# A change to a kernel

A Trainium2 kernel in raw Bass. Each change is traced through the code before it is run; then its result is given, and at the end why.

## The inputs

From the reference program:

~~~python
D_MODEL = 1024
BATCH = 1
SEQ = 512
DEPTH = 1
CHUNK = 64
N_META = 16
LN_EPS = 1e-5
RMS_EPS = 1e-6
HG_HEADS = 8
HG_DK = 128
HG_DV = D_MODEL // HG_HEADS
HG_K_WIDTH = HG_HEADS * HG_DK
HG_V_WIDTH = HG_HEADS * HG_DV
LRU_WIDTH = D_MODEL
LRU_BLOCKS = 8
LRU_BLOCK = LRU_WIDTH // LRU_BLOCKS
CONV_W = 4
LRU_C = 8.0
SPLIT_SIZES = (HG_K_WIDTH, HG_K_WIDTH, HG_V_WIDTH, HG_V_WIDTH, LRU_WIDTH, LRU_WIDTH, D_MODEL, D_MODEL)
IN_COLS = 2 * HG_K_WIDTH + 2 * HG_V_WIDTH + 2 * LRU_WIDTH + 2 * D_MODEL
N_EXPERTS = 64
TOP_K = 6
D_EXPERT = 256
D_SHARED = 256
ROUTED_SCALE = 2.5
EXPERT_BLOCK = 128
DEEPNORM_ALPHA = (2.0 * DEPTH) ** 0.25
DEEPNORM_BETA = (8.0 * DEPTH) ** -0.25
kernel_name = 'hybrid_hgrn2_rglru_moe_block'
~~~

The reference program's inputs, by name, type and shape:

~~~text
x: float32 [1, 512, 1024]
meta_tokens: float32 [16, 1024]
ln_in_g: float32 [1024]
ln_in_b: float32 [1024]
w_in: float32 [1, 1024, 8192]
b_in: float32 [1, 8192]
hg_lb_logits: float32 [2, 1024]
hg_norm_g: float32 [1, 128]
conv_w: float32 [1, 4, 1024]
conv_b: float32 [1, 1024]
lru_wa: float32 [1, 8, 128, 128]
lru_ba: float32 [1, 1024]
lru_wx: float32 [1, 8, 128, 128]
lru_bx: float32 [1, 1024]
lru_lambda: float32 [1, 1024]
w_out: float32 [1, 1024, 1024]
ln1_g: float32 [1, 1024]
ln1_b: float32 [1, 1024]
router_w: float32 [1, 1024, 64]
router_bias: float32 [1, 64]
we_gate: float32 [1, 64, 1024, 256]
we_up: float32 [1, 64, 1024, 256]
we_down: float32 [1, 64, 256, 1024]
ws_gate: float32 [1, 1024, 256]
ws_up: float32 [1, 1024, 256]
ws_down: float32 [1, 256, 1024]
ln2_g: float32 [1, 1024]
ln2_b: float32 [1, 1024]
~~~

## The kernel

This version passes the check below. Parts that the changes do not touch are left out, as marked.

~~~python
from contextlib import ExitStack
import numpy as np
import concourse.bass as bass
from concourse import mybir
P = 128
D = 1024
KB = D // P
META = 16
T = 512
TA = META + T
TT = T // P
# ... lines 12 to 18 stand in the diff
NCH = T // CHUNK
CONV_W = 4
E = 64
# ... lines 22 to 26 left out
QUAD = 4
QUADS_MAX = ITEMS // QUAD
CHUNK_W = 2048
CHUNKS = 3
RAW = 6
FAR = 4096.0
ALPHA = 2.0 ** 0.25
# ... lines 34 to 42 stand in the diff
F32R = mybir.dt.float32r
BF16 = mybir.dt.bfloat16
I32 = mybir.dt.int32
AX = mybir.AxisListType.X
class Steps:
    def __init__(self, eng, sem, base=0):
        self.eng, self.sem, self.base, self.n = eng, sem, base, 0
    def __call__(self, ins):
        self.n += 1
        ins.then_inc(self.sem, 1)
        self.eng.wait_ge(self.sem, self.base + self.n)
    def add(self, ins):
        self.n += 1
        ins.then_inc(self.sem, 1)
    def sync(self):
        self.eng.wait_ge(self.sem, self.base + self.n)
def program(nc, a, out, stop=9, dbg=None):
    with ExitStack() as whole:
        sems = {}
        def sem(name):
            if name not in sems:
                sems[name] = whole.enter_context(nc.semaphore(name))
            return sems[name]
        top = [(nc.sbuf_base + 63) // 64 * 64]
        def sb(name, shape, dt=F32, at=None):
            size = int(np.prod(shape[1:])) * (2 if dt == BF16 else 4)
            if at is None:
                at = top[0]
                top[0] += (size + 63) // 64 * 64
                assert top[0] <= nc.sbuf_usable_end, (name, top[0])
            return nc.alloc_sbuf_tensor_at(name, shape, dt, offset=at)
        pair = [whole.enter_context(nc.psum_tensor(f"pair{i}", [P, 1024], F32)) for i in range(4)]
        banks = [pair[i // 2][:, (i % 2) * 512:(i % 2) * 512 + 512] for i in range(8)]
        mem = {}
        mem["ident"] = sb("ident", [P, P])
        mem["ones"] = sb("ones", [P, P])
        mem["acc"] = sb("acc", [P, TT, D])
        raw_at = top[0]
# ... lines 81 to 91 stand in the diff
        mem["weight_of"] = sb("weight_of", [P, ITEMS, TT, 3], BF16)
        mem["expert_of"] = sb("expert_of", [1, ITEMS], I32)
# ... lines 94 to 99 stand in the diff
        top[0] = phase
        experts(nc, a, sem, sb, banks, pair, mem, stop, dbg)
        if stop <= 4:
            dump(nc, sem, dbg, mem["acc"][:, :, :])
# ... lines 104 to 146 stand in the diff
                sp.dma_start(xin[:, t], a["x"][t * P:(t + 1) * P]).then_inc(x_here[t], 16)
            sp.dma_start(xin[0:META, TT], a["meta"]).then_inc(x_here[TT], 16)
            sp.dma_start(ident[:], a["ident"]).then_inc(consts, 16)
# ... lines 150 to 156 stand in the diff
        def _(v):
            st = Steps(v, sem("dve_step"))
            st.add(v.memset(ones[:], 1.0))
            for t in range(TT + 1):
# ... lines 161 to 164 left out
                st(v.bn_aggr(mv[0:n, t], stats[0:n, t]))
                v.tensor_scalar(rs[0:n, t, 0:1], mv[0:n, t, 1:2], LN_EPS, None, ALU.add).then_inc(var_ready, 1)
            for t in range(TT + 1):
# ... lines 168 to 183 stand in the diff
            for t in range(TT + 1):
# ... lines 185 to 199 stand in the diff
                                    ident[0:META, 0:META])
# ... lines 201 to 216 stand in the diff
        derived = sb("derived", [P, HEADS, 4])
        own = [sb(f"own{s}", [P, 4]) for s in range(2)]
        sig_f = sb_low("sig_f", [P, TA])
        f = sb_low("f", [P, TA])
        kk = sb_low("kk", [P, TA])
        b = sb_low("b", [P, TA])
# ... lines 223 to 230 stand in the diff
        kTm = sb("kTm", [META, P])
        vt = sb("vt", [P, TT, P])
        vm = sb("vm", [META, P])
# ... lines 234 to 239 stand in the diff
        xc = sb("xc", [P, TA])
        rr = sb("rr", [P, TA])
        ii = sb("ii", [P, TA])
# ... lines 243 to 249 left out
        BF_, BQ_, BV_, BX_ = banks[0], banks[1], banks[2], banks[3]
        B4, B7 = banks[6], banks[7]
        B5, B6 = banks[4], banks[5]
# ... lines 253 to 269 stand in the diff
                pe.sem_inc(sem(name), 1)
            with pe.Fori(0, HEADS // 2) as r:
                for s in range(2):
# ... lines 273 to 309 stand in the diff
                    for t in range(TT):
                        pe.transpose(B4[:, t * P:(t + 1) * P], k_st[:, META + t * P:META + (t + 1) * P], ident[:])
                    pe.wait_ge(sem("x_taken"), j + 1)
                    pe.transpose(B7[0:META, 256:384], k_st[:, 0:META], ident[:]).then_inc(pe_sem["kt_done"], 1)
                    pe.wait_ge(sem("q_taken"), j + 1)
                    project(BQ_, GL).then_inc(pe_sem["l_done"], 1)
                    pe.wait_ge(sem("xc_ready"), j + 1)
                    pe.wait_ge(sem(f"lw_here_{s}"), 16 * r + 16)
# ... lines 318 to 322 left out
                    last.then_inc(pe_sem["ri_done"], 1)
# ... lines 324 to 330 left out
                    last.then_inc(pe_sem["sc_done"], 1)
                    pe.wait_ge(sem("ri_taken"), j + 2)
                    pe.matmul(B7[:, 384:512], kTm[:], vm[:], start=True, stop=True)
                    for c in range(NCH - 1):
                        t, h0 = c // 2, CHUNK * (c % 2)
# ... lines 336 to 342 stand in the diff
                    for c in range(NCH):
                        t, h0 = c // 2, CHUNK * (c % 2)
                        o = (B4, B6)[c % 2][:, t * CHUNK:(t + 1) * CHUNK]
                        pe.matmul(o, vt[h0:h0 + CHUNK, t], sc[h0:h0 + CHUNK, t], start=True, stop=False)
                        last = pe.matmul(o, S[:, c], q_st[:, c * CHUNK:(c + 1) * CHUNK], start=False, stop=True)
                    last.then_inc(pe_sem["out_done"], 1)
                    pe.wait_ge(sem("x_taken"), j + 1)
                    project(BX_, GLRU).then_inc(pe_sem["lru_done"], 1)
                    pe.wait_ge(sem("o2_ready"), j + 1)
                    pe.matmul(B5[:, 0:T], ones[:], o2[:], start=True, stop=True).then_inc(pe_sem["rms_done"], 1)
        @block.scalar
        def _(act):
# ... lines 355 to 357 left out
            act.activation(derived[:, :, 0], derived[:, :, 1], ACT.Sigmoid).then_inc(sem("elam_ready"), 1)
            with act.Fori(0, HEADS // 2) as r:
                for s in range(2):
                    j = 2 * r + s
                    c = lambda n: par[s][:, n:n + 1]
                    act.wait_ge(sem(f"par_here_{s}"), 32 * r + 32)
# ... lines 364 to 379 stand in the diff
                    for i in range(NSUB):
                        n = SUB * (i + 1)
                        act.activation(k_in[:, i, :, 0:n], k_in[:, i, :, 0:n], ACT.Exp)
# ... lines 383 to 393 stand in the diff
                    act.activation(ii[:, 0:META], B7[:, 48:64], ACT.Sigmoid, bias=c(C_BI))
                    act.activation(ii[:, META:TA], B6[:, 0:T], ACT.Sigmoid, bias=c(C_BI)).then_inc(sem("ri_taken"), 1)
                    act.wait_ge(sem("ri_taken"), j + 2)
                    act.wait_ge(sem("gelu_arg"), j + 1)
                    act.activation(gt[:], gt[:], ACT.Sigmoid, scale=GELU_B).then_inc(sem("gelu_sig"), 1)
                    act.activation(la[:], rr[:], ACT.Exp, scale=own[s][:, 2:3])
# ... lines 400 to 410 stand in the diff
                    act.activation(rms[:], B5[:, 0:T], ACT.Sqrt, bias=eps[:], scale=1.0 / P).then_inc(sem("rms_ready"), 1)
        @block.vector
        def _(v):
            N = 42
            st0 = Steps(v, sem("dve2_step"))
# ... lines 416 to 418 left out
            v.wait_ge(sem("all_cols_here"), 16)
# ... lines 420 to 423 left out
            v.sem_inc(sem("lam_ready"), 1)
# ... lines 425 to 432 left out
            for n in (11, 9, 7, 5, 3, 1):
                st0(v.tensor_tensor(ac, ac, s2, ALU.mult))
                st0(v.tensor_scalar(ac, ac, 2.0 / n, None, ALU.add))
            st0(v.tensor_tensor(ac, ac, t_, ALU.mult))
# ... lines 437 to 442 stand in the diff
                    st = Steps(v, sem("dve2_step"), N * j + st0.n)
                    c = lambda n: par[s][:, n:n + 1]
                    v.wait_ge(sem(f"par_here_{s}"), 32 * r + 32)
                    st(v.tensor_copy(own[s][:], derived[:, bass.ds(j, 1)].rearrange("p a n -> p (a n)")))
# ... lines 447 to 463 stand in the diff
                        st.add(v.tensor_tensor(k_in[:, i, :, 0:n], mid[:, :, i].broadcast_to([P, NCH, n]),
# ... lines 465 to 481 stand in the diff
                    kc = chunked(kk[:, META:TA])
                    for i in range(NSUB):
                        n = SUB * (i + 1)
# ... lines 485 to 490 stand in the diff
                    st(v.tensor_tensor(gt[:], gx[:], gx[:], ALU.mult))
                    st(v.tensor_scalar(gt[:], gt[:], GELU_A, 1.0, ALU.mult, ALU.add))
                    v.tensor_tensor(gt[:], gt[:], gx[:], ALU.mult).then_inc(sem("gelu_arg"), 1)
                    v.wait_ge(pe_sem["sc_done"], j + 1)
# ... lines 495 to 497 left out
                    v.wait_ge(pe_sem["kv_done"], j + 1)
                    st(v.tensor_copy(S[:, 0], B7[:, 384:512]))
                    for n in range(1, NCH):
                        ins = v.scalar_tensor_tensor(S[:, n], S[:, n - 1], eb[:, n * CHUNK - 1:n * CHUNK],
# ... lines 502 to 504 left out
                        else:
                            ins.then_inc(sem("S_ready"), 1)
# ... lines 507 to 524 left out
                                                  ALU.mult, ALU.mult))
                    v.wait_ge(sem("o_taken"), j + 2)
# ... lines 527 to 535 stand in the diff
    src = a["w_gate_up"][expert, :, c] if c < 2 else a["w_down"][expert]
    return sp.dma_start(raw[:, slot], src).then_inc(sem(f"raw_here_{slot}"), 16)
# ... lines 538 to 544 stand in the diff
    rw = sb("rw", [P, KB, E])
    rbias = sb("rbias", [P, E])
# ... lines 547 to 550 left out
    mv = sb("mv1", [P, TT, 2])
    rs = sb("rs1", [P, TT, 2])
    before = sb("before", [P, P])
    before2 = sb("before2", [P, P])
    onehot = sb("onehot", [P, ITEMS])
    steps64 = sb("steps64", [P, 12])
    steps4 = sb("steps4", [P, 12])
# ... lines 558 to 569 stand in the diff
                         (steps64, "steps64"), (steps4, "steps4"), (e_col, "e_col"), (iota, "iota"),
                         (onehot, "onehot")):
                src = a[n].broadcast_to([P, E]) if n == "router_bias" else a[n]
                sp.dma_start(t[:], src).then_inc(sem("route_here"), 16)
            sp.dma_start(ws_gu[:], a["ws_gate_up"]).then_inc(sem("shared_here"), 16)
            sp.dma_start(ws_dn[:], a["ws_down"]).then_inc(sem("shared_here"), 16)
            for n in range(RAW - 2):
                load_chunk(sp, a, raw, sem, n, n // CHUNKS, n % CHUNKS)
        @block.tensor
        def _(pe):
            for t in range(TT):
# ... lines 581 to 591 stand in the diff
                if t >= 2:
                    pe.wait_ge(sem("h1T_taken"), t - 1)
# ... lines 594 to 597 left out
        def _(v):
            st = Steps(v, sem("ln1_step"))
            v.wait_ge(sem("ln1_here"), 32)
            def normed(t):
# ... lines 602 to 605 left out
                v.tensor_tensor(acc[:, t], acc[:, t], b1[:], ALU.add).then_inc(sem("h1_ready"), 1)
# ... lines 607 to 610 left out
            for t in range(TT):
# ... lines 612 to 618 left out
                v.tensor_scalar(rs[:, t, 0:1], mv[:, t, 1:2], LN_EPS, None, ALU.add).then_inc(sem("var1_ready"), 1)
# ... lines 620 to 624 left out
        def _(act):
            for t in range(TT):
                act.wait_ge(sem("var1_ready"), t + 1)
                act.activation(rs[:, t, 1:2], rs[:, t, 0:1], ACT.Sqrt).then_inc(sem("std1_ready"), 1)
                act.wait_ge(sem("h1_ready"), t + 1)
                act.activation(x_hi[:, t], acc[:, t].rearrange("p (q k) -> p k q", k=KB), ACT.Copy)\
                   .then_inc(sem("x_hi_ready"), 1)
                act.wait_ge(sem("h1T_done"), t + 1)
                act.activation(h1T[:, :, t * P:(t + 1) * P], pair[2 + t % 2][:, :].rearrange("p (k c) -> p k c", k=KB),
                               ACT.Copy).then_inc(sem("h1T_taken"), 1)
# ... lines 635 to 643 left out
    pw = sb("pw", [P, TT, 2 * E])
# ... lines 645 to 653 left out
    with nc.Block() as block:
        R, PO, W_, SM = banks[0], banks[1], banks[6], banks[7]
        @block.sync
        def _(sp):
            for n in range(RAW - 2, RAW):
                load_chunk(sp, a, raw, sem, n, n // CHUNKS, n % CHUNKS)
        @block.tensor
        def _(pe):
# ... lines 662 to 712 left out
        def _(act):
            act.wait_ge(sem("logits_done"), 1)
            act.activation(sc[:].rearrange("p t e -> p (t e)"), R[:, 0:TT * E], ACT.Sigmoid).then_inc(sem("scores_ready"), 1)
            for j in range(2):
                act.wait_ge(sem("shared_up_done"), j + 1)
                act.activation(aT[:, j], banks[2 + j][:, :], ACT.Silu).then_inc(sem("silu_ready"), 1)
            act.wait_ge(sem("pwT_done"), 1)
            act.activation(pwT[:].rearrange("p t c -> p (t c)"), PO[:, :], ACT.Copy).then_inc(sem("pwT_ready"), 1)
        @block.vector
        def _(v):
# ... lines 723 to 788 left out
def experts(nc, a, sem, sb, banks, pair, mem, stop, dbg):
    ident, acc, raw, iota = (mem[n] for n in ("ident", "acc", "raw", "iota"))
# ... lines 791 to 799 left out
    ST = [sb(f"ST{n}", [P, TT, P], F32R) for n in range(QUAD)]
# ... lines 801 to 809 left out
    with nc.Block() as block:
        @block.sync
        def _(sp):
# ... lines 813 to 831 left out
        def _(pe):
# ... lines 833 to 844 left out
                    last.then_inc(sem("x_done"), 1)
# ... lines 846 to 881 left out
            def slots_turned(q):
                pe.wait_ge(sem("S_built"), q + 1)
                pe.wait_ge(sem("sum_free"), 2 * TT * q + 2 * TT + 2)
                for u in range(QUAD):
                    for t in range(TT):
                        at = (u % 2) * 512 + t * P
# ... lines 888 to 932 left out
        def _(act):
            def split_hi(q, u, c):
                act.activation(split[c][:, 0], here(act, q, u, c), ACT.Copy).then_inc(sem(f"hi{c}_ready"), 1)
# ... lines 936 to 941 left out
                    act.wait_ge(sem("x_done"), KB * r + k + 1)
# ... lines 943 to 946 left out
            with act.Fori(0, quads(act)) as q:
                for u in range(QUAD):
# ... lines 949 to 954 left out
                    if u == 1:
                        act.wait_ge(sem("st_done"), q + 1)
                        for m in range(2):
                            ins = act.activation(ST[m][:].rearrange("p t c -> p (t c)"),
# ... lines 959 to 968 left out
        def split_lo(eng, q, u, c, cols, name):
            eng.wait_ge(sem(f"hi{c}_ready"), QUAD * q + u + 1)
            n = CHUNKS * u + c
            eng.tensor_tensor(split[c][:, 1, cols], raw[:, n % RAW, cols], split[c][:, 0, cols].bitcast(F32),
                              ALU.subtract).then_inc(sem(name), 1)
        @block.vector
        def _(v):
            def build(r):
                at = slot_of[:, bass.ds(QUAD * r, QUAD)].rearrange("p u t -> p t u")\
# ... lines 978 to 985 left out
                    v.wait_ge(sem("x_done"), KB * r + k + 1)
# ... lines 987 to 1003 left out
            with v.Fori(0, n_quads) as q:
                for u in range(QUAD):
# ... lines 1006 to 1012 left out
                    if u == 1:
# ... lines 1014 to 1016 left out
                        for m in range(2):
                            ins = v.tensor_copy(ST[2 + m][:].rearrange("p t c -> p (t c)"),
# ... lines 1019 to 1037 left out
        def _(pool):
            def lo(q, u, c):
                split_lo(pool, q, u, c, slice(LD, CHUNK_W), f"lo{c}_pool")
            def copies(r):
                for m in range(2):
                    ins = pool.tensor_copy(Sb[:, :, :, m], Sr[:].bitcast(F32))
# ... lines 1044 to 1048 left out
            for n in range(QUAD):
                pool.memset(y[n][:].bitcast(F32), 0.0)
                ins = pool.memset(ST[n][:].bitcast(F32), 0.0)
# ... lines 1052 to 1062 left out
def output_norm(nc, a, sem, sb, mem, out):
    acc = mem["acc"]
# ... lines 1065 to 1067 left out
    mv = sb("mv2", [P, TT, 2])
    rs = sb("rs2", [P, TT, 2])
    with nc.Block() as block:
        @block.sync
        def _(sp):
            sp.dma_start(g2[:], a["norm_rows"][4:5].broadcast_to([P, D])).then_inc(sem("ln2_here"), 16)
            sp.dma_start(b2[:], a["norm_rows"][5:6].broadcast_to([P, D])).then_inc(sem("ln2_here"), 16)
            for t in range(TT):
                sp.wait_ge(sem("out_ready"), t + 1)
                sp.dma_start(out[t * P:(t + 1) * P], acc[:, t]).then_inc(sem("stored"), 16)
            sp.wait_ge(sem("stored"), 16 * TT)
        @block.scalar
        def _(act):
            for t in range(TT):
                act.wait_ge(sem("var2_ready"), t + 1)
                act.activation(rs[:, t, 1:2], rs[:, t, 0:1], ACT.Sqrt).then_inc(sem("std2_ready"), 1)
        @block.vector
        def _(v):
            st = Steps(v, sem("ln2_step"))
            def stats_of(t):
                st(v.bn_stats(stats[:, t, 0], acc[:, t, 0:512]))
                st(v.bn_stats(stats[:, t, 1], acc[:, t, 512:1024]))
                st(v.bn_aggr(mv[:, t], stats[:, t]))
                v.tensor_scalar(rs[:, t, 0:1], mv[:, t, 1:2], LN_EPS, None, ALU.add).then_inc(sem("var2_ready"), 1)
            stats_of(0)
            for t in range(TT):
                if t + 1 < TT:
                    stats_of(t + 1)
                v.wait_ge(sem("std2_ready"), t + 1)
                st(v.reciprocal(rs[:, t, 0:1], rs[:, t, 1:2]))
                st(v.tensor_scalar(acc[:, t], acc[:, t], mv[:, t, 0:1], rs[:, t, 0:1], ALU.subtract, ALU.mult))
                v.wait_ge(sem("ln2_here"), 32)
                st(v.tensor_tensor(acc[:, t], acc[:, t], g2[:], ALU.mult))
                v.tensor_tensor(acc[:, t], acc[:, t], b2[:], ALU.add).then_inc(sem("out_ready"), 1)
def dump(nc, sem, dbg, ap):
    with nc.Block() as block:
        @block.sync
        def _(sp):
            sp.dma_start(dbg, ap).then_inc(sem("dumped"), 16)
            sp.wait_ge(sem("dumped"), 16)
def layout(i):
    w = {}
# ... lines 1110 to 1124 stand in the diff
    w["ident"] = np.eye(P, dtype=np.float32)
    s, t = np.arange(P)[:, None] % CHUNK, np.arange(CHUNK)[None]
    w["cmask"] = (s <= t).astype(np.float32)
    r = np.ones((P, TA), np.float32)
# ... lines 1129 to 1135 stand in the diff
    w["ws_down"] = i["ws_down"][0].reshape(2, P, D).transpose(1, 0, 2)
    w["w_gate_up"] = np.concatenate([i["we_gate"][0], i["we_up"][0]], axis=2).reshape(E, P, 2, CHUNK_W)
# ... lines 1138 to 1159 left out
~~~

## The check

Each version is built for the chip and then run in the instruction-level simulator with its race detector on. The run must end, and the outputs must be finite and agree with the reference within bounds. A version can fail by a data race, a semaphore race, a deadlock, NaN or inf, wrong values, a read of memory that it has not written, or a refusal by the build. The simulator fills memory that was never written with NaN and refuses most reads of bytes that still belong to an earlier tile. The race detector takes semaphore waits and drains, with what follows from them, as order. Queue order serves between TensorE's matmuls and transposes, except in the row-tile case below; on another engine it does not order a compute instruction's write after an earlier compute instruction's read, whatever the distance. It also counts as data races, when nothing orders them, two engines on one PSUM bank and 32-partition quadrant, reads included; two matmuls from different row tiles of one tiling mode into one bank and quadrant; and two Pool instructions in which different Q7 cores both read or both write the same 16 partitions, the cores being counted from each operand's start partition. A wait on an engine's compute instruction covers its earlier compute instructions. Most reads of SBUF or PSUM bytes last written under another tensor's name are refused, padding included.

## Change 1, to the kernel above

~~~diff
--- before.py
+++ after.py
@@ -12,7 +12,9 @@
 HEADS = 8
 GROUPS = 8
 GQ, GF, GV, GO, GX, GL, GHG, GLRU = range(8)
-W_ORDER = (GF, GQ, GV, GX, GO, GL, GHG, GLRU)
+PAIRS = GROUPS // 2
+PARTS = 4
+W_ORDER = (GF, GV, GQ, GX, GO, GL, GHG, GLRU)
 CHUNK = 64
 SUB = 16
 NSUB = CHUNK // SUB
@@ -34,9 +36,9 @@
 LN_EPS, RMS_EPS = 1e-5, 1e-6
 ROUTED_SCALE = 2.5
 GELU_A, GELU_B = 0.044715, 2.0 * 0.7978845608028654
-(C_BQ, C_BF, C_BG, C_BX, C_BL, C_BHG, C_BLRU, C_NG, C_W0, C_W1, C_W2, C_W3, C_CB, C_BA,
- C_BI) = range(15)
-NCOL = 15
+(C_BQ, C_BF, C_BV, C_BG, C_BX, C_BL, C_BHG, C_BLRU, C_NG, C_W0, C_W1, C_W2, C_W3, C_CB, C_BA,
+ C_BI) = range(16)
+NCOL = 16
 ALU = mybir.AluOpType
 ACT = mybir.ActivationFunctionType
 F32 = mybir.dt.float32
@@ -81,11 +83,6 @@
         mem["raw"] = sb("raw", [P, RAW, CHUNK_W])
         mem["merged"] = sb("merged", [P, HEADS, T], at=raw_at + (RAW - 2) * CHUNK_W * 4)
         persist = top[0]
-        top[0] = raw_at
-        front(nc, a, sem, sb, banks, mem, stop, dbg, top)
-        if stop <= 2:
-            return
-        top[0] = persist
         mem["x_hi"] = sb("x_hi", [P, TT, KB, P], F32R)
         mem["x_lo"] = sb("x_lo", [P, TT, KB, P], F32R)
         mem["slot_of"] = sb("slot_of", [P, ITEMS + QUAD, TT])
@@ -94,6 +91,12 @@
         mem["quads"] = sb("quads", [1, 1], I32)
         mem["iota"] = sb("iota", [P, SLOTS])
         phase = top[0]
+        mem["w_raw"] = sb("w_raw", [P, PAIRS, 2, D])
+        after_w = top[0]
+        front(nc, a, sem, sb, banks, mem, stop, dbg, top, raw_at, persist, phase, after_w)
+        if stop <= 2:
+            return
+        top[0] = after_w
         out_and_route(nc, a, sem, sb, banks, pair, mem, stop, dbg)
         if stop <= 3:
             return
@@ -104,43 +107,53 @@
             return
         top[0] = phase
         output_norm(nc, a, sem, sb, mem, out)
-def front(nc, a, sem, sb, banks, mem, stop, dbg, top):
-    ident, ones, h_res, merged = mem["ident"], mem["ones"], mem["acc"], mem["merged"]
-    low = [top[0]]
-    top[0] += RAW * CHUNK_W * 4
+def front(nc, a, sem, sb, banks, mem, stop, dbg, top, raw_at, persist, phase, after_w):
+    ident, ones, acc, merged, w_raw = (mem[n] for n in ("ident", "ones", "acc", "merged", "w_raw"))
+    low, low_end = [raw_at], raw_at + (RAW - 2) * CHUNK_W * 4
     def sb_low(name, shape):
         at = low[0]
         low[0] += int(np.prod(shape[1:])) * 4
-        assert low[0] <= top_low
+        assert low[0] <= low_end
         return sb(name, shape, at=at)
-    top_low = low[0] + (RAW - 2) * CHUNK_W * 4
-    hT = sb("hT", [P, KB, TA])
-    w = [sb(f"w{s}", [P, GROUPS, KB, P]) for s in range(2)]
+    top[0] = persist
+    hT = [sb(f"hT{n}", [P, KB, T], F32R) for n in range(2)]
+    hTm = sb("hTm", [P, KB, META])
     par = [sb(f"par{s}", [P, NCOL]) for s in range(2)]
     lw = [sb(f"lw{s}", [P, 2, P]) for s in range(2)]
-    vb = [sb(f"vb{s}", [1, P]) for s in range(2)]
     cols = sb("cols", [P, 2, KB])
     cmask = sb("cmask", [P, CHUNK])
+    assert top[0] <= phase
+    top[0] = after_w
+    w = sb("w_parts", [P, PARTS, 2, D], F32R)
     reset = sb("reset", [P, TA])
-    def load_head(sp, j, s):
-        for n in range(0, GROUPS, 2):
-            sp.dma_start(w[s][:, n:n + 2], a["w_in"][j, :, n:n + 2]).then_inc(sem(f"w_here_{n // 2}_{s}"), 16)
-            if n == 0:
-                sp.dma_start(par[s][:], a["head_cols"][j]).then_inc(sem(f"par_here_{s}"), 16)
-                sp.dma_start(vb[s][:], a["v_bias"][j]).then_inc(sem(f"par_here_{s}"), 16)
-                sp.dma_start(lw[s][:], a["lru_w"][j]).then_inc(sem(f"lw_here_{s}"), 16)
+    g_row = sb("g_row", [P, D], at=low_end + 4 * T * 4)
+    b_row = sb("b_row", [P, D], at=low_end + 6 * T * 4)
+    def load_params(sp, j, s):
+        sp.dma_start(par[s][:], a["head_cols"][j]).then_inc(sem(f"par_here_{s}"), 16)
+        sp.dma_start(lw[s][:], a["lru_w"][j]).then_inc(sem(f"lw_here_{s}"), 16)
+    def load_pair(sp, j, m):
+        sp.dma_start(w_raw[:, m], a["w_in"][j, :, m]).then_inc(sem(f"w_here_{m}"), 16)
+    def split_hi(act, j, n):
+        act.wait_ge(sem(f"w_here_{n // 2}"), 16 * j + 16)
+        act.activation(w[:, n % PARTS, 0], w_raw[:, n // 2, n % 2], ACT.Copy).then_inc(sem("w_hi_ready"), 1)
+    def split_lo(pool, j, n):
+        pool.wait_ge(sem("w_hi_ready"), GROUPS * j + n + 1)
+        pool.tensor_tensor(w[:, n % PARTS, 1], w_raw[:, n // 2, n % 2], w[:, n % PARTS, 0].bitcast(F32),
+                           ALU.subtract).then_inc(sem("w_lo_ready"), 1)
+    def residual(eng, st, t):
+        st(eng.tensor_tensor(acc[:, t], acc[:, t], g_row[:], ALU.mult))
+        st(eng.tensor_tensor(acc[:, t], acc[:, t], b_row[:], ALU.add))
     both = top[0]
     with nc.Block() as block:
         xin = sb("xin", [P, TT + 1, D])
         stats = sb("stats", [P, TT + 1, 2, 6])
         mv = sb("mv", [P, TT + 1, 2])
         rs = sb("rs", [P, TT + 1, 2])
-        g_row = sb("g_row", [P, D])
-        b_row = sb("b_row", [P, D])
+        h = [sb_low(f"h{n}", [P, T]) for n in range(4)]
         x_here = [sem(f"x_here{t}") for t in range(TT + 1)]
         consts, rows_here = sem("consts_here"), sem("rows_here")
         var_ready, std_ready, xn_ready = sem("var_ready"), sem("std_ready"), sem("xn_ready")
-        tr_ready, tr_taken = sem("tr_ready"), sem("tr_taken")
+        tr_ready = sem("tr_ready")
         @block.sync
         def _(sp):
             for t in range(TT):
@@ -150,7 +163,10 @@
             sp.dma_start(cols[:, 0:2], a["norm_cols"]).then_inc(consts, 16)
             sp.dma_start(cmask[:], a["cmask"]).then_inc(consts, 16)
             sp.dma_start(reset[:], a["reset"]).then_inc(consts, 16)
-            load_head(sp, 0, 0)
+            load_pair(sp, 0, 0)
+            load_params(sp, 0, 0)
+            for m in range(1, PAIRS):
+                load_pair(sp, 0, m)
             sp.dma_start(g_row[:], a["norm_rows"][0:1].broadcast_to([P, D])).then_inc(rows_here, 16)
             sp.dma_start(b_row[:], a["norm_rows"][1:2].broadcast_to([P, D])).then_inc(rows_here, 16)
         @block.vector
@@ -168,16 +184,17 @@
                 n = P if t < TT else META
                 v.wait_ge(std_ready, t + 1)
                 st(v.reciprocal(rs[0:n, t, 0:1], rs[0:n, t, 1:2]))
-                v.tensor_scalar(xin[0:n, t], xin[0:n, t], mv[0:n, t, 0:1], rs[0:n, t, 0:1],
+                v.tensor_scalar(acc[:, t] if t < TT else xin[0:n, t], xin[0:n, t], mv[0:n, t, 0:1], rs[0:n, t, 0:1],
                                 ALU.subtract, ALU.mult).then_inc(xn_ready, 1)
             v.wait_ge(consts, 64)
             for k in range(KB):
-                v.wait_ge(tr_ready, k + 1)
-                v.tensor_scalar(hT[:, k, META:TA], banks[k % 4][:, 0:T], cols[:, 0, k:k + 1],
-                                cols[:, 1, k:k + 1], ALU.mult, ALU.add).then_inc(tr_taken, 1)
+                v.wait_ge(sem("h_ready"), k + 1)
+                st(v.tensor_copy(hT[0][:, k], h[k % 4][:]))
+                v.tensor_tensor(hT[1][:, k], h[k % 4][:], hT[0][:, k].bitcast(F32), ALU.subtract)\
+                 .then_inc(sem("h_split"), 1)
             v.wait_ge(tr_ready, KB + 1)
             for k in range(KB):
-                v.tensor_scalar(hT[:, k, 0:META], banks[4][:, k * META:(k + 1) * META], cols[:, 0, k:k + 1],
+                v.tensor_scalar(hTm[:, k], banks[4][:, k * META:(k + 1) * META], cols[:, 0, k:k + 1],
                                 cols[:, 1, k:k + 1], ALU.mult, ALU.add)
         @block.scalar
         def _(act):
@@ -185,15 +202,24 @@
                 n = P if t < TT else META
                 act.wait_ge(var_ready, t + 1)
                 act.activation(rs[0:n, t, 1:2], rs[0:n, t, 0:1], ACT.Sqrt).then_inc(std_ready, 1)
+            act.wait_ge(consts, 64)
+            for k in range(KB):
+                act.wait_ge(tr_ready, k + 1)
+                if k >= 4:
+                    act.wait_ge(sem("h_split"), k - 3)
+                act.activation(h[k % 4][:], banks[k % 4][:, 0:T], ACT.Identity, scale=cols[:, 0, k:k + 1],
+                               bias=cols[:, 1, k:k + 1]).then_inc(sem("h_ready"), 1)
+                if k % 2:
+                    split_hi(act, 0, k // 2)
         @block.tensor
         def _(pe):
             pe.wait_ge(consts, 64)
             pe.wait_ge(xn_ready, TT + 1)
             for k in range(KB):
                 if k >= 4:
-                    pe.wait_ge(tr_taken, k - 3)
+                    pe.wait_ge(sem("h_ready"), k - 3)
                 for t in range(TT):
-                    last = pe.transpose(banks[k % 4][:, t * P:(t + 1) * P], xin[:, t, k::KB], ident[:])
+                    last = pe.transpose(banks[k % 4][:, t * P:(t + 1) * P], acc[:, t, k::KB], ident[:])
                 last.then_inc(tr_ready, 1)
             for k in range(KB):
                 last = pe.transpose(banks[4][:, k * META:(k + 1) * META], xin[0:META, TT, k::KB],
@@ -201,16 +227,13 @@
             last.then_inc(tr_ready, 1)
         @block.gpsimd
         def _(pool):
-            gst = Steps(pool, sem("pool_step"))
-            pool.wait_ge(rows_here, 32)
-            for t in range(TT):
-                pool.wait_ge(xn_ready, t + 1)
-                gst(pool.tensor_tensor(h_res[:, t], xin[:, t], g_row[:], ALU.mult))
-                gst(pool.tensor_tensor(h_res[:, t], h_res[:, t], b_row[:], ALU.add))
+            for n in range(PARTS):
+                split_lo(pool, 0, n)
     if stop <= 1:
-        dump(nc, sem, dbg, hT[:, :, :])
+        dump(nc, sem, dbg, acc[:, :, :])
         return
     top[0] = both
+    low[0] = raw_at
     with nc.Block() as block:
         all_cols = sb("all_cols", [P, 3, HEADS])
         lam = sb("lam", [P, 6, HEADS])
@@ -223,8 +246,8 @@
         q = sb_low("q", [P, T])
         eq = sb_low("eq", [P, T])
         eb = sb_low("eb", [P, T])
-        q_in = sb("q_in", [P, T])
-        q_st = sb("q_st", [P, T])
+        q_in = sb_low("q_in", [P, T])
+        q_st = sb_low("q_st", [P, T])
         k_in = sb_low("k_in", [P, NSUB, NCH, CHUNK])
         k_st = sb("k_st", [P, TA])
         kT = sb("kT", [P, TT, P])
@@ -234,6 +257,8 @@
         sc = sb("sc", [P, TT, CHUNK])
         S = sb_low("S", [P, NCH, P])
         o2 = sb("o2", [P, T])
+        vT = o2
+        vTm = sb("vTm", [P, META])
         rms = sb("rms", [P, T])
         y = sb("y", [P, T])
         xr = sb("xr", [P, CONV_W - 1 + TA])
@@ -253,17 +278,26 @@
         halves = lambda t: t[:, :].rearrange("p (t h s) -> p t h s", t=TT, h=2)
         of_half = lambda bank: bank[:, 0:TT * CHUNK].rearrange("p (t s) -> p t s", t=TT)
         chunked = lambda t: t.rearrange("p (c s) -> p c s", c=NCH)
-        per_head = ("f_done q_done v_done x_done o_done l_done hg_done lru_done kt_done ri_done sc_done "
+        per_head = ("f_done q_done v_done vt_done x_done o_done l_done hg_done lru_done kt_done ri_done sc_done "
                     "kv_done out_done rms_done").split()
         pe_sem = {n: sem("pe_" + n) for n in per_head}
         @block.sync
         def _(sp):
             sp.dma_start(all_cols[:], a["all_cols"]).then_inc(sem("all_cols_here"), 16)
-            load_head(sp, 1, 1)
+            def load_head(j, s, params=True):
+                for m in range(PAIRS):
+                    sp.wait_ge(sem("w_lo_ready"), GROUPS * (j - 1) + 2 * m + 2)
+                    if m < 2:
+                        sp.wait_ge(pe_sem[("v_done", "x_done")[m]], j)
+                    load_pair(sp, j, m)
+                    if m == 0 and params:
+                        load_params(sp, j, s)
+            load_head(1, 1)
             with sp.Fori(1, HEADS // 2) as r:
                 for s in range(2):
                     sp.wait_ge(sem("merged_done"), 2 * r + s - 1)
-                    load_head(sp, 2 * r + s, s)
+                    load_head(2 * r + s, s)
+            load_head(HEADS, 0, False)
         @block.tensor
         def _(pe):
             for name in ("o_taken", "ri_taken", "l_taken", "hg_taken", "lru_taken"):
@@ -273,37 +307,31 @@
                     j = 2 * r + s
                     def project(bank, g, meta_at=None, after=None):
                         n = W_ORDER.index(g)
-                        pe.wait_ge(sem(f"w_here_{n // 2}_{s}"), 16 * r + 16)
+                        pe.wait_ge(sem("w_lo_ready"), GROUPS * j + n + 1)
                         for k in range(KB):
-                            last = pe.matmul(bank[:, 0:T], w[s][:, n, k], hT[:, k, META:TA],
-                                             start=(k == 0), stop=(k == KB - 1))
+                            for m, (pw, ph) in enumerate(((0, 0), (0, 1), (1, 0))):
+                                last = pe.matmul(bank[:, 0:T], w[:, n % PARTS, pw, k * P:(k + 1) * P], hT[ph][:, k],
+                                                 start=(k == 0 and m == 0), stop=(k == KB - 1 and m == 2))
                         if meta_at is not None:
                             if after:
                                 pe.wait_ge(sem(after), j + 1)
                             for k in range(KB):
-                                last = pe.matmul(B7[:, meta_at:meta_at + META], w[s][:, n, k],
-                                                 hT[:, k, 0:META], start=(k == 0), stop=(k == KB - 1))
+                                last = pe.matmul(B7[:, meta_at:meta_at + META], w_raw[:, n // 2, n % 2, k * P:(k + 1) * P],
+                                                 hTm[:, k], start=(k == 0), stop=(k == KB - 1))
                         return last
                     pe.wait_ge(sem("o_taken"), j + 1)
                     pe.wait_ge(sem("ri_taken"), j + 1)
                     project(BF_, GF, 0).then_inc(pe_sem["f_done"], 1)
+                    pe.wait_ge(sem("hg_taken"), j + 1)
+                    project(BV_, GV, 64, "f_taken").then_inc(pe_sem["v_done"], 1)
                     pe.wait_ge(sem("l_taken"), j + 1)
                     project(BQ_, GQ).then_inc(pe_sem["q_done"], 1)
-                    pe.wait_ge(sem("hg_taken"), j + 1)
-                    pe.wait_ge(sem(f"w_here_{W_ORDER.index(GV) // 2}_{s}"), 16 * r + 16)
-                    pe.wait_ge(sem(f"par_here_{s}"), 32 * r + 32)
-                    for t in range(TT + 1):
-                        n = P if t < TT else META
-                        if t == TT:
-                            pe.wait_ge(sem("f_taken"), j + 1)
-                        o = BV_[:, t * P:(t + 1) * P] if t < TT else B7[0:META, 128:256]
-                        c0 = META + t * P if t < TT else 0
-                        for k in range(KB):
-                            pe.matmul(o, hT[:, k, c0:c0 + n], w[s][:, W_ORDER.index(GV), k], start=(k == 0), stop=False)
-                        last = pe.matmul(o, ones[0:1, 0:n], vb[s][:], start=False, stop=True)
-                    last.then_inc(pe_sem["v_done"], 1)
+                    pe.wait_ge(sem("v_taken"), j + 1)
+                    for t in range(TT):
+                        pe.transpose(BV_[:, t * P:(t + 1) * P], vT[:, t * P:(t + 1) * P], ident[:])
+                    pe.transpose(B7[0:META, 128:256], vTm[:], ident[:]).then_inc(pe_sem["vt_done"], 1)
                     pe.wait_ge(sem("lru_taken"), j + 1)
-                    project(BX_, GX, 16, "v_taken").then_inc(pe_sem["x_done"], 1)
+                    project(BX_, GX, 16, "vt_taken").then_inc(pe_sem["x_done"], 1)
                     pe.wait_ge(sem("f_taken"), j + 1)
                     project(BF_, GO).then_inc(pe_sem["o_done"], 1)
                     pe.wait_ge(sem("qk_ready"), j + 1)
@@ -336,7 +364,7 @@
                         last = pe.matmul((B5, B6)[c % 2][:, t * P:(t + 1) * P], kT[h0:h0 + CHUNK, t],
                                          vt[h0:h0 + CHUNK, t], start=True, stop=True)
                     last.then_inc(pe_sem["kv_done"], 1)
-                    pe.wait_ge(sem("v_taken"), j + 1)
+                    pe.wait_ge(sem("vt_taken"), j + 1)
                     project(BV_, GHG).then_inc(pe_sem["hg_done"], 1)
                     pe.wait_ge(sem("sc_ready"), j + 1)
                     pe.wait_ge(sem("S_ready"), j + 1)
@@ -364,16 +392,23 @@
                     act.wait_ge(pe_sem["f_done"], j + 1)
                     act.activation(sig_f[:, 0:META], B7[:, 0:META], ACT.Sigmoid, bias=c(C_BF))
                     act.activation(sig_f[:, META:TA], BF_[:, 0:T], ACT.Sigmoid, bias=c(C_BF)).then_inc(sem("f_taken"), 1)
-                    act.wait_ge(pe_sem["q_done"], j + 1)
-                    act.activation(eq[:], BQ_[:, 0:T], ACT.Sigmoid, bias=c(C_BQ)).then_inc(sem("sigq_ready"), 1)
+                    split_hi(act, j, 4)
                     act.wait_ge(sem("f_ready"), j + 1)
                     act.activation(u[:], f[:], ACT.Ln).then_inc(sem("lf_ready"), 1)
                     act.wait_ge(pe_sem["v_done"], j + 1)
+                    act.activation(vTm[:], B7[:, 64:64 + META], ACT.Identity, bias=c(C_BV))
+                    act.activation(vT[:], BV_[:, 0:T], ACT.Identity, bias=c(C_BV)).then_inc(sem("v_taken"), 1)
+                    split_hi(act, j, 5)
+                    act.wait_ge(pe_sem["q_done"], j + 1)
+                    act.activation(eq[:], BQ_[:, 0:T], ACT.Sigmoid, bias=c(C_BQ)).then_inc(sem("sigq_ready"), 1)
+                    split_hi(act, j, 6)
+                    act.wait_ge(pe_sem["vt_done"], j + 1)
                     act.activation(vm[:], B7[0:META, 128:256], ACT.Copy)
-                    act.activation(vt[:].rearrange("p t c -> p (t c)"), BV_[:, 0:T], ACT.Copy).then_inc(sem("v_taken"), 1)
+                    act.activation(vt[:].rearrange("p t c -> p (t c)"), BV_[:, 0:T], ACT.Copy).then_inc(sem("vt_taken"), 1)
                     act.wait_ge(pe_sem["x_done"], j + 1)
                     act.activation(xr[:, 3:3 + META], B7[:, 16:16 + META], ACT.Identity, bias=c(C_BX))
                     act.activation(xr[:, 3 + META:3 + TA], BX_[:, 0:T], ACT.Identity, bias=c(C_BX)).then_inc(sem("x_taken"), 1)
+                    split_hi(act, j, 7)
                     act.wait_ge(sem("args_ready"), j + 1)
                     act.activation(eq[:], eq[:], ACT.Exp)
                     act.activation(eb[:], b[:, META:TA], ACT.Exp)
@@ -383,11 +418,13 @@
                     act.activation(k_st[:], k_st[:], ACT.Exp).then_inc(sem("exps_ready"), 1)
                     act.wait_ge(pe_sem["o_done"], j + 1)
                     act.activation(sg[0][:], BF_[:, 0:T], ACT.Sigmoid, bias=c(C_BG)).then_inc(sem("sigo_ready"), 1)
+                    split_hi(act, j + 1, 0)
                     act.wait_ge(pe_sem["kt_done"], j + 1)
                     act.activation(kTm[:], B7[0:META, 256:384], ACT.Copy)
                     act.activation(kT[:].rearrange("p t c -> p (t c)"), B4[:, 0:T], ACT.Copy).then_inc(sem("kt_taken"), 1)
                     act.wait_ge(pe_sem["l_done"], j + 1)
                     act.activation(gx[:], BQ_[:, 0:T], ACT.Identity, bias=c(C_BL)).then_inc(sem("l_taken"), 1)
+                    split_hi(act, j + 1, 1)
                     act.wait_ge(pe_sem["ri_done"], j + 1)
                     act.activation(rr[:, 0:META], B7[:, 32:48], ACT.Sigmoid, bias=c(C_BA))
                     act.activation(rr[:, META:TA], B5[:, 0:T], ACT.Sigmoid, bias=c(C_BA))
@@ -400,11 +437,13 @@
                     act.activation(pp[:], rr[:], ACT.Tanh, scale=own[s][:, 3:4]).then_inc(sem("a_ready"), 1)
                     act.wait_ge(pe_sem["hg_done"], j + 1)
                     act.activation(sg[1][:], BV_[:, 0:T], ACT.Sigmoid, bias=c(C_BHG)).then_inc(sem("hg_taken"), 1)
+                    split_hi(act, j + 1, 2)
                     act.wait_ge(pe_sem["out_done"], j + 1)
                     act.activation(halves(o2)[:, :, 0], of_half(B4), ACT.Square)
                     act.activation(halves(o2)[:, :, 1], of_half(B6), ACT.Square).then_inc(sem("o2_ready"), 1)
                     act.wait_ge(pe_sem["lru_done"], j + 1)
                     act.activation(sg[2][:], BX_[:, 0:T], ACT.Sigmoid, bias=c(C_BLRU)).then_inc(sem("lru_taken"), 1)
+                    split_hi(act, j + 1, 3)
                     act.wait_ge(sem("u2_ready"), j + 1)
                     act.activation(pp[:], pp[:], ACT.Sqrt, scale=2.0).then_inc(sem("u_root"), 1)
                     act.wait_ge(pe_sem["rms_done"], j + 1)
@@ -437,6 +476,9 @@
             st0(v.tensor_tensor(ac, ac, lam[:, 2], ALU.add))
             st0.add(v.tensor_scalar(derived[:, :, 2], ac, -8.0, None, ALU.mult))
             st0(v.tensor_scalar(derived[:, :, 3], ac, 8.0, None, ALU.mult))
+            v.wait_ge(sem("rows_here"), 32)
+            for t in range(TT // 2):
+                residual(v, st0, t)
             with v.Fori(0, HEADS // 2) as r:
                 for s in range(2):
                     j = 2 * r + s
@@ -447,17 +489,10 @@
                     v.wait_ge(sem("f_taken"), j + 1)
                     st(v.tensor_scalar(f[:], sig_f[:], own[s][:, 1:2], own[s][:, 0:1], ALU.mult, ALU.add))
                     v.tensor_scalar(kk[:], f[:], -1.0, 1.0, ALU.mult, ALU.add).then_inc(sem("f_ready"), 1)
-                    v.wait_ge(sem("sigq_ready"), j + 1)
-                    v.scalar_tensor_tensor(q[:], BQ_[:, 0:T], c(C_BQ), eq[:], ALU.add, ALU.mult).then_inc(sem("q_taken"), 1)
                     v.wait_ge(sem("lf_ready"), j + 1)
                     st(v.tensor_tensor_scan(b[:], reset[:], u[:], 0.0, ALU.mult, ALU.add))
                     b4 = b[:, META:TA].rearrange("p (c i s) -> p c i s", c=NCH, i=NSUB)
                     mid = b4[:, :, :, SUB // 2 - 1:SUB // 2]
-                    v.wait_ge(sem("q_taken"), j + 1)
-                    st.add(v.tensor_tensor(eq[:].rearrange("p (c i s) -> p (c i) s", c=NCH, i=NSUB),
-                                           b4.rearrange("p c i s -> p (c i) s"),
-                                           mid.rearrange("p c i s -> p (c i) s").broadcast_to([P, NCH * NSUB, SUB]),
-                                           ALU.subtract))
                     bc = chunked(b[:, META:TA])
                     for i in range(NSUB):
                         n = SUB * (i + 1)
@@ -465,17 +500,17 @@
                                                bc[:, :, 0:n], ALU.subtract))
                     st.add(v.tensor_tensor(chunked(k_st[:, META:TA]), bc[:, :, CHUNK - 1:CHUNK].broadcast_to([P, NCH, CHUNK]),
                                            bc, ALU.subtract))
-                    st(v.tensor_tensor(k_st[:, 0:META], b[:, META - 1:META].broadcast_to([P, META]), b[:, 0:META],
-                                       ALU.subtract))
+                    st.add(v.tensor_tensor(k_st[:, 0:META], b[:, META - 1:META].broadcast_to([P, META]), b[:, 0:META],
+                                           ALU.subtract))
+                    v.wait_ge(sem("sigq_ready"), j + 1)
+                    v.scalar_tensor_tensor(q[:], BQ_[:, 0:T], c(C_BQ), eq[:], ALU.add, ALU.mult).then_inc(sem("q_taken"), 1)
+                    v.wait_ge(sem("q_taken"), j + 1)
+                    st.add(v.tensor_tensor(eq[:].rearrange("p (c i s) -> p (c i) s", c=NCH, i=NSUB),
+                                           b4.rearrange("p c i s -> p (c i) s"),
+                                           mid.rearrange("p c i s -> p (c i) s").broadcast_to([P, NCH * NSUB, SUB]),
+                                           ALU.subtract))
+                    st.sync()
                     v.sem_inc(sem("args_ready"), 1)
-                    v.wait_ge(sem("x_taken"), j + 1)
-                    st(v.tensor_scalar(xc[:], xr[:, 3:3 + TA], c(C_W3), c(C_CB), ALU.mult, ALU.add))
-                    for i in range(3):
-                        ins = v.scalar_tensor_tensor(xc[:], xr[:, i:i + TA], c(C_W0 + i), xc[:], ALU.mult, ALU.add)
-                        if i < 2:
-                            st(ins)
-                        else:
-                            ins.then_inc(sem("xc_ready"), 1)
                     v.wait_ge(sem("exps_ready"), j + 1)
                     st.add(v.tensor_tensor(q_in[:], q[:], eq[:], ALU.mult))
                     st.add(v.tensor_tensor(q_st[:], q[:], eb[:], ALU.mult))
@@ -485,6 +520,14 @@
                         st.add(v.tensor_tensor(k_in[:, i, :, 0:n], k_in[:, i, :, 0:n], kc[:, :, 0:n], ALU.mult))
                     st(v.tensor_tensor(k_st[:], k_st[:], kk[:], ALU.mult))
                     v.sem_inc(sem("qk_ready"), 1)
+                    v.wait_ge(sem("x_taken"), j + 1)
+                    st(v.tensor_scalar(xc[:], xr[:, 3:3 + TA], c(C_W3), c(C_CB), ALU.mult, ALU.add))
+                    for i in range(3):
+                        ins = v.scalar_tensor_tensor(xc[:], xr[:, i:i + TA], c(C_W0 + i), xc[:], ALU.mult, ALU.add)
+                        if i < 2:
+                            st(ins)
+                        else:
+                            ins.then_inc(sem("xc_ready"), 1)
                     v.wait_ge(sem("sigo_ready"), j + 1)
                     v.scalar_tensor_tensor(sg[0][:], BF_[:, 0:T], c(C_BG), sg[0][:], ALU.add, ALU.mult).then_inc(sem("o_taken"), 1)
                     v.wait_ge(sem("l_taken"), j + 2)
@@ -527,9 +570,22 @@
                     st(v.tensor_tensor(y[:], y[:], sg[0][:], ALU.mult))
                     v.wait_ge(sem("hg_taken"), j + 2)
                     st(v.tensor_tensor(y[:], y[:], sg[1][:], ALU.mult))
+                    v.wait_ge(sem("residual_done"), 1)
                     v.tensor_tensor(merged[:, bass.ds(j, 1), :].rearrange("p a t -> p (a t)"), y[:], gx[:],
                                     ALU.add).then_inc(sem("merged_done"), 1)
                     assert st.n == N, st.n
+        @block.gpsimd
+        def _(pool):
+            gst = Steps(pool, sem("pool_step"))
+            pool.wait_ge(sem("rows_here"), 32)
+            for t in range(TT // 2, TT):
+                residual(pool, gst, t)
+            pool.sem_inc(sem("residual_done"), 1)
+            with pool.Fori(0, HEADS) as j:
+                for n in range(PARTS, GROUPS):
+                    split_lo(pool, j, n)
+                for n in range(PARTS):
+                    split_lo(pool, j + 1, n)
     if stop <= 2:
         dump(nc, sem, dbg, merged[:, :, :])
 def load_chunk(sp, a, raw, sem, slot, expert, c):
@@ -538,7 +594,7 @@
 def out_and_route(nc, a, sem, sb, banks, pair, mem, stop, dbg):
     ident, ones, acc, merged, raw = (mem[n] for n in ("ident", "ones", "acc", "merged", "raw"))
     x_hi, x_lo = mem["x_hi"], mem["x_lo"]
-    w_out = sb("w_out", [P, HEADS, D])
+    w_out = mem["w_raw"]
     g1 = sb("g1", [P, D])
     b1 = sb("b1", [P, D])
     h1T = sb("h1T", [P, KB, T])
@@ -558,12 +614,8 @@
     e_col = sb("e_col", [P, 1])
     iota = mem["iota"]
     with nc.Block() as block:
-        for_out = [sem(f"w_out_here{n}") for n in range(2)]
         @block.sync
         def _(sp):
-            for n in range(2):
-                sp.dma_start(w_out[:, :, n * 512:(n + 1) * 512], a["w_out"][:, :, n * 512:(n + 1) * 512])\
-                  .then_inc(for_out[n], 16)
             sp.dma_start(g1[:], a["norm_rows"][2:3].broadcast_to([P, D])).then_inc(sem("ln1_here"), 16)
             sp.dma_start(b1[:], a["norm_rows"][3:4].broadcast_to([P, D])).then_inc(sem("ln1_here"), 16)
             for t, n in ((rw, "router_w"), (rbias, "router_bias"), (before, "before"), (before2, "before2"),
@@ -581,11 +633,11 @@
                 if t >= 2:
                     pe.wait_ge(sem("mix_taken"), t - 1)
                 for n in range(2):
-                    if t == 0:
-                        pe.wait_ge(for_out[n], 16)
                     for j in range(HEADS):
+                        if t == 0 and n == 0 and j % 2 == 0:
+                            pe.wait_ge(sem(f"w_here_{j // 2}"), 16 * (HEADS + 1))
                         last = pe.matmul(banks[2 * (t % 2) + n][:, :], merged[:, j, t * P:(t + 1) * P],
-                                         w_out[:, j, n * 512:(n + 1) * 512], start=(j == 0), stop=(j == HEADS - 1))
+                                         w_out[:, j // 2, j % 2, n * 512:(n + 1) * 512], start=(j == 0), stop=(j == HEADS - 1))
                 last.then_inc(sem("mix_done"), 1)
             for t in range(TT):
                 pe.wait_ge(sem("h1_ready"), t + 1)
@@ -1110,15 +1162,17 @@
     w["x"] = i["x"][0]
     w["meta"] = i["meta_tokens"]
     w["w_in"] = i["w_in"][0].reshape(P, KB, GROUPS, HEADS, P).transpose(3, 0, 2, 1, 4)[:, :, list(W_ORDER)]
+    w["w_in"] = np.concatenate([w["w_in"].reshape(HEADS, P, GROUPS * D),
+                                i["w_out"][0].reshape(1, HEADS, P, D).transpose(0, 2, 1, 3).reshape(1, P, HEADS * D)])
+    w["w_in"] = w["w_in"].reshape(HEADS + 1, P, PAIRS, 2, D)
     b = i["b_in"][0].reshape(GROUPS, HEADS, P)
     lb = i["hg_lb_logits"].reshape(2, HEADS, P)
     ng = np.broadcast_to(i["hg_norm_g"].reshape(1, P), (HEADS, P))
     cw = i["conv_w"][0].reshape(CONV_W, HEADS, P)
     h = lambda n: i[n][0].reshape(HEADS, P)
-    w["head_cols"] = np.stack([b[GQ], b[GF], b[GO], b[GX], b[GL], b[GHG], b[GLRU], ng, cw[0], cw[1],
+    w["head_cols"] = np.stack([b[GQ], b[GF], b[GV], b[GO], b[GX], b[GL], b[GHG], b[GLRU], ng, cw[0], cw[1],
                                cw[2], cw[3], h("conv_b"), h("lru_ba"), h("lru_bx")], axis=2)
     w["all_cols"] = np.stack([h("lru_lambda"), lb[0], lb[1]], axis=0).transpose(2, 0, 1)
-    w["v_bias"] = b[GV].reshape(HEADS, 1, P)
     w["lru_w"] = np.stack([i["lru_wa"][0], i["lru_wx"][0]], axis=2)
     w["norm_cols"] = np.stack([i["ln_in_g"].reshape(P, KB), i["ln_in_b"].reshape(P, KB)], axis=1)
     w["norm_rows"] = np.stack([i["ln_in_g"], i["ln_in_b"], i["ln1_g"][0], i["ln1_b"][0], i["ln2_g"][0], i["ln2_b"][0]])
@@ -1129,7 +1183,6 @@
     r[:, 0] = 0
     r[:, META::CHUNK] = 0
     w["reset"] = r
-    w["w_out"] = i["w_out"][0].reshape(HEADS, P, D).transpose(1, 0, 2)
     w["router_w"] = i["router_w"][0].reshape(P, KB, E)
     w["router_bias"] = i["router_bias"]
     w["ws_gate_up"] = np.concatenate([i["ws_gate"][0], i["ws_up"][0]], axis=1).reshape(P, KB, 2 * F)
~~~

### Trace

1. Hunks in order.
   - Constants: `PAIRS`, `PARTS`, new `W_ORDER` (GF, GV, GQ, GX, ...), `C_BV`, `NCOL = 16`.
   - `program`: `w_raw` allocated after `phase`, `front` called later with `raw_at, persist, phase, after_w`.
   - `front` allocations: `hT` pair F32R, `hTm`, `w_parts`, `g_row`/`b_row` on top of `merged`; `vb` gone; `load_head` replaced by `load_params`, `load_pair`, `split_hi`, `split_lo`, `residual`.
   - First block: normalised x goes to `acc`, ACT makes `h[0..3]` from banks 0-3, DVE splits into `hT[0]`, `hT[1]`; Pool splits weight groups 0-3.
   - Second block: `q_in`, `q_st` low; `vT = o2`, `vTm`; SP loop; PE projections in three products; V is projected transposed, then turned; ACT gains `split_hi` calls; DVE reorders the q and conv work; Pool does residuals and splits.
   - `out_and_route`: `w_out` is `w_raw`, waits on `w_here_m` at 144.
   - `layout`: `w_in` gets a ninth row holding `w_out`; `b[GV]` enters `head_cols`; `v_bias`, `w_out` go.

2. Do the new column indices match the layout? The range lists BQ, BF, BV, BG, BX, BL, BHG, BLRU, NG, four conv weights, CB, BA, BI: 16. The stack lists `b[GQ], b[GF], b[GV], b[GO], b[GX], b[GL], b[GHG], b[GLRU], ng, cw0..3, conv_b, lru_ba, lru_bx`: 16, in the same order. Agreed.

3. Does the space fit? `persist` to `phase` holds `x_hi` and `x_lo` (32768 bytes) plus tables whose `ITEMS` and `SLOTS` are left out. The front needs 32768 + 512 + 128 + 2048 + 64 + 256 = 35776 there, so the tables must give 3008. The printed lines do not fix `ITEMS`, nor the tensors of lines 243-249. No total can be formed; nothing printed shows an overflow.

4. `g_row` at `low_end + 8192`, 4096 bytes, and `b_row` at `+12288` lie on `merged` heads 4-5 and 6-7. Could `merged` be written while they are still read? DVE finishes its residuals through `st0` steps before the head loop, and Pool's finish before `pool.sem_inc(sem("residual_done"), 1)`, since each goes through `gst`, which waits. DVE waits `residual_done` before writing `merged`. Closed.

5. First block, banks 0-3. Trip k=0: PE transposes four tiles of `acc` after `xn_ready` 5 and increments `tr_ready`; ACT waits 1, writes `h[0]`, increments `h_ready`; DVE waits 1, copies into `hT[0]`, subtracts into `hT[1]`, increments `h_split`. Trip k=4: PE waits `h_ready` 1 before bank 0, ACT waits `h_split` 1 before `h[0]`. Trip k=7: both wait 4. Reads are finished before each overwrite. Bank 4 is read by DVE alone after `tr_ready` 9. No PSUM pair is left unordered.

6. First block, weights. ACT calls `split_hi(act, 0, k // 2)` at k = 1, 3, 5, 7, so n = 0..3, waiting `w_here_0`, `w_here_0`, `w_here_1`, `w_here_1` at 16. SP loads all four pairs without waiting. Pool waits `w_hi_ready` 1..4 and raises `w_lo_ready` to 4. Pool reads and writes SBUF only, which the Trainium skill's GPSIMD page requires. The block ends.

7. Which semaphores did the removed `vb` serve? Before, `load_head` had
   `sp.dma_start(par[s][:], ...).then_inc(sem(f"par_here_{s}"), 16)` and
   `sp.dma_start(vb[s][:], ...).then_inc(sem(f"par_here_{s}"), 16)`,
   so each head gave `par_here_s` 32. Now `load_params` has only
   `sp.dma_start(par[s][:], a["head_cols"][j]).then_inc(sem(f"par_here_{s}"), 16)`,
   with `lw` on its own `lw_here_s`. Each head gives 16.

8. Were the waits adjusted? The PE wait on `par_here` at 32 is deleted with the old V loop. ACT's head-loop line
   `act.wait_ge(sem(f"par_here_{s}"), 32 * r + 32)`
   lies just before the hunk that begins at line 364 and is in no hunk. DVE's
   `v.wait_ge(sem(f"par_here_{s}"), 32 * r + 32)`
   lies between the hunk ending at 442 and the one beginning at 447, also untouched. Both still ask 32 at r = 0, s = 0.

9. Run it. At r=0, s=0, `par_here_0` has 16, from `load_params(sp, 0, 0)` in the first block. ACT and DVE wait for 32. The next increment of `par_here_0` would be `load_params` for head 2, inside `sp.Fori(1, ...)` at r=1, s=0, after `sp.wait_ge(sem("merged_done"), 1)`. `merged_done` comes from DVE at the end of head 0, which stands behind its own wait for 32.

10. Could SP get there another way? It stops even earlier: `load_head(1, 1)` for m=0 passes `w_lo_ready` 2 (value already 4), then waits `pe_sem["v_done"]` 1. PE runs GF for head 0 and raises `f_done`, then `project(BV_, GV, 64, "f_taken")` waits `f_taken` 1. ACT raises `f_taken` only after its `par_here_0` wait. So PE waits on ACT, SP on PE, and ACT and DVE on SP. Pool, after the residuals, waits `w_hi_ready` 5, from ACT's `split_hi(act, j, 4)`, which comes later still. Every engine stops.

11. Might an unseen line add the missing 16? In the old code the two loads met the wait of 32 exactly, and the left-out lines are unchanged; no printed line gives another increment. An unseen one cannot be assumed.

12. Does anything in the second block fail before that stop? Before the stop DVE runs the lam steps and residuals for tiles 0-1, Pool residuals for tiles 2-3: different tiles of `acc`, shared reads only. PE's GF reads `w` parts 0 hi and lo after `w_lo_ready` 1, `w_raw[:, 0, 0]` and `hTm`, whose writes precede the block's end. Banks 0 and 7 are touched by PE only. Nothing races there.

13. Remaining places briefly. Reloading pair 0 waits `v_done`, pair 1 `x_done`, which cover the meta reads of `w_raw` for GF, GV and GX. The count `N = 42` is kept: moved DVE steps keep their number, and the k_st meta step becomes `st.add`, still one. The ninth `w_in` row reshapes to `[P, PAIRS, 2, D]`, matching `w_out[:, j // 2, j % 2, ...]`. These hold.

14. Weighing. The one fault found is the halved `par_here` increment against the unchanged waits of 32, met on every schedule in head 0, with ACT, DVE, PE, SP and Pool stopped in a cycle. The remaining uncertainty is unseen space, which could make the build refuse first. The forecast is a deadlock.

Verdict before the run: it deadlocks (chance of passing: 3 in 100).

### Result

The version deadlocked.

~~~text
DeadlockException: Deadlock detected!
simulate(): machine quiescent with 38 timeline(s) still parked — deadlock:
  Core 0: PE waits for ACT, ACT waits for SP, SP waits for PE.
  The program has branches, so an instruction said to be still to come may never run.
  Core 0: PE is stuck at I-574 (Matmult, kernel.py:319): f_taken (Sem146) is 0 and must be >= 1. ACT I-1208 (Activation,
~~~

## Trying a fix

Steps 7 to 10 found this: PE stands at `f_taken` 0 against 1 because ACT waits for `par_here_0` at 32 and holds 16. Both printed consumer waits, on ACT and DVE, must count one load of 16 per use of `par[s]`.

~~~diff
--- before.py
+++ after.py
@@ -389,5 +389,5 @@
                     j = 2 * r + s
                     c = lambda n: par[s][:, n:n + 1]
-                    act.wait_ge(sem(f"par_here_{s}"), 32 * r + 32)
+                    act.wait_ge(sem(f"par_here_{s}"), 16 * r + 16)
                     act.wait_ge(pe_sem["f_done"], j + 1)
                     act.activation(sig_f[:, 0:META], B7[:, 0:META], ACT.Sigmoid, bias=c(C_BF))
@@ -485,5 +485,5 @@
                     st = Steps(v, sem("dve2_step"), N * j + st0.n)
                     c = lambda n: par[s][:, n:n + 1]
-                    v.wait_ge(sem(f"par_here_{s}"), 32 * r + 32)
+                    v.wait_ge(sem(f"par_here_{s}"), 16 * r + 16)
                     st(v.tensor_copy(own[s][:], derived[:, bass.ds(j, 1)].rearrange("p a n -> p (a n)")))
                     v.wait_ge(sem("f_taken"), j + 1)
~~~

Each use of `par[s]` now waits for exactly the one load that fills it, and the reload for head j + 2 stands behind `merged_done`, so it cannot race with either wait. The build already accepted the space. Past the old stop, the weight ring, the bank 7 hand-overs and the shared `vT` and `o2` bytes trace clean in the printed lines; a fault resting on left-out lines, or wrong values, is the remaining risk. Chance of passing: 87 in 100.

The patched version passed the check.

The pass confirms that the two waits, each counting 16 per `par` load, end the deadlock, and that what lies past the old stop, reached for the first time, holds in the simulator; the patched version was not run on a chip. The patch cures the fault: each wait still covers its own load, no order is added and no part of the change is given up. The two lines were only tested together.

## Why change 1 failed

The rule comes from the code's arithmetic: a wait can pass only if the increments that can come before it reach its count, and the next `par` load into the same set stands behind `merged_done`, which the waiting engines must first bring about. Before the change the `v_bias` load supplied the other 16 that these same lines ask for. A chip would hang too (not run); the Trainium skill's page on debugging hangs lists unsatisfiable semaphore waits as a cause.

The trace in hindsight. The forecast of a deadlock was right, and steps 7 to 10 decided it.

Step 14 is false in "ACT, DVE, PE, SP and Pool stopped in a cycle": the message's ring is PE, ACT and SP. DVE waits on `par_here_0` and Pool on `w_hi_ready` 5, but none of those three waits on either at that point.

Step 12 leaves out bank 2, where PE has issued GV's main matmuls before the `f_taken` wait; its finding stands. Steps 3 and 11 rested on left-out lines: the deadlock shows that the build did not refuse the space and that no unseen increment rescued the wait. Apart from the count `N = 42`, which an assert tests while the program is built, step 13's findings concern lines beyond the stop; the patched version ran through those lines and passed.

To carry over. When a change removes one of several increments of a semaphore, a DMA's or an engine's, recount the increments that can come before each remaining wait on it and compare them with its count, on every engine, including lines outside the diff.
